# A change to a kernel

A Trainium2 kernel in Tile. Each change is traced through the code before it is run; then its result is given, and at the end why.

## The inputs

From the reference program:

~~~python
D_MODEL = 1024
BATCH = 1
SEQ = 1024
DEPTH = 1
ATT_HEADS = 8
ATT_KV_HEADS = 2
ATT_HEAD_DIM = 64
ATT_GROUP = ATT_HEADS // ATT_KV_HEADS
WINDOW = 128
ATT_BLOCK = 128
RET_HEADS = 4
RET_KEY_DIM = 128
RET_VAL_DIM = 256
RET_CHUNK = 128
D_FF = -(-8 * D_MODEL // (3 * 256)) * 256
EPS = 1e-6
ATT_Q_W = ATT_HEADS * ATT_HEAD_DIM
ATT_KV_W = ATT_KV_HEADS * ATT_HEAD_DIM
RET_QK_W = RET_HEADS * RET_KEY_DIM
RET_V_W = RET_HEADS * RET_VAL_DIM
IN_WIDTHS = (ATT_Q_W, ATT_KV_W, ATT_KV_W, RET_QK_W, RET_QK_W, RET_V_W, RET_V_W, D_MODEL, D_MODEL)
D_IN = sum(IN_WIDTHS)
kernel_name = "hybrid_swa_sink_alibi_retention_gated_swiglu"
_drawn_inputs = setup_inputs
def setup_inputs(seed: int = 0) -> dict:
    key = jax.random.key(seed)
    ks = jax.random.split(key, 16)
    f32 = jnp.float32
    def w(k, shape, fan_in):
        return jax.random.normal(k, shape, f32) * (fan_in ** -0.5)
    return {
        "x": jax.random.normal(ks[0], (BATCH, SEQ, D_MODEL), f32),
        "norm_mix": 1.0 + 0.02 * jax.random.normal(ks[1], (DEPTH, D_MODEL), f32),
        "w_in": w(ks[2], (DEPTH, D_MODEL, D_IN), D_MODEL),
        "att_sinks": 0.5 * jax.random.normal(ks[3], (DEPTH, ATT_HEADS), f32),
        "ret_gn_gain": 1.0 + 0.02 * jax.random.normal(ks[4], (DEPTH, RET_V_W), f32),
        "w_att_o": w(ks[5], (DEPTH, ATT_Q_W, D_MODEL), ATT_Q_W),
        "w_ret_o": w(ks[6], (DEPTH, RET_V_W, D_MODEL), RET_V_W),
        "w_out": w(ks[7], (DEPTH, D_MODEL, D_MODEL), D_MODEL),
        "norm_ffn": 1.0 + 0.02 * jax.random.normal(ks[8], (DEPTH, D_MODEL), f32),
        "w_gate": w(ks[9], (DEPTH, D_MODEL, D_FF), D_MODEL),
        "w_up": w(ks[10], (DEPTH, D_MODEL, D_FF), D_MODEL),
        "w_down": w(ks[11], (DEPTH, D_FF, D_MODEL), D_FF),
        "final_norm": 1.0 + 0.02 * jax.random.normal(ks[12], (D_MODEL,), f32),
    }
def setup_inputs(seed=0):
    import zlib
    import numpy as np
    out = dict(_drawn_inputs(seed))
    spreads = {}
    factors = {'norm_mix': 3.416,
     'att_sinks': 35.392,
     'ret_gn_gain': 8.0,
     'norm_ffn': 12.333,
     'final_norm': 8.352}
    for name, (base, spread) in spreads.items():
        noise = np.random.default_rng([zlib.crc32(name.encode()), seed]).standard_normal(out[name].shape)
        drawn = base * np.exp(spread * noise) if base else spread * noise
        out[name] = __import__('jax').numpy.asarray(drawn.astype(out[name].dtype))
    for name, factor in factors.items():
        out[name] = (out[name] * factor).astype(out[name].dtype)
    return out
~~~

## The kernel

This version passes the check below. Parts that the changes do not touch are left out, as marked.

~~~python
from contextlib import ExitStack
import numpy as np
import concourse.bass as bass
import concourse.tile as tile
from concourse import mybir
from concourse.masks import make_identity
from concourse._compat import with_exitstack
F32 = mybir.dt.float32
F32R = mybir.dt.float32r
AF = mybir.ActivationFunctionType
ALU = mybir.AluOpType
P = 128
S = 1024
D = 1024
FF = 2816
KD = D // P
NH = 2
HT = S // NH
NB = S // P
NF = FF // P
EPS = 1e-6
@with_exitstack
def trunk(ctx, tc, xT, gmix, gffn, ggn, gfin, sinks, w_in, w_rv, w_att_o, w_ret_o, w_out,
# ... lines 24 to 26 left out
    U_AK, U_AV, U_AQ, U_GR, U_GA, U_RQ, U_RK, U_RG = 0, 1, 2, 6, 14, 22, 26, 30
    const = ctx.enter_context(tc.tile_pool(name="const", bufs=1))
    sm = ctx.enter_context(tc.tile_pool(name="sm", bufs=3))
    up = ctx.enter_context(tc.tile_pool(name="up", bufs=NSLOT))
    wst = ExitStack()
    wp = wst.enter_context(tc.tile_pool(name="wp", bufs=4))
    dr = ctx.enter_context(tc.tile_pool(name="dr", bufs=1, space=bass.MemoryType.DRAM))
    pj = ctx.enter_context(tc.tile_pool(name="pj", bufs=4, space=bass.MemoryType.PSUM))
    pa = ctx.enter_context(tc.tile_pool(name="pa", bufs=4, space=bass.MemoryType.PSUM))
    def ut(name, dt=F32):
        return up.tile([P, HT], dt, tag="u", name=name)
    def bank(name):
        return pj.tile([P, 512], F32, tag="pj", name=name)
    def abank(name):
        return pa.tile([P, 512], F32, tag="pa", name=name)
    def cload(src, name, pool=None, dt=F32):
        t = (pool or const).tile(list(src.shape), dt, name=name)
        nc.gpsimd.dma_start(t, src)
        return t
    gmix_s = const.tile([P, KD], F32, name="gmix_s")
    nc.scalar.dma_start(gmix_s, gmix)
    ident = const.tile([P, P], F32, name="ident")
    make_identity(nc, ident)
    ones = const.tile([P, 1], F32, name="ones")
    nc.gpsimd.memset(ones, 1.0)
    mhalf = const.tile([P, 4], F32, name="mhalf")
    nc.gpsimd.memset(mhalf, -0.5)
    d_m1 = dr.tile([KD, NH, P, HT], F32, name="d_m1")
    d_gr = dr.tile([KD, NH, P, HT], F32, name="d_gr")
    d_on = dr.tile([KD, NH, P, HT], F32, name="d_on")
    d_x2 = dr.tile([KD, NH, P, HT], F32, name="d_x2")
    d_X = dr.tile([7, NF // 2, P, HT], F32, name="d_X")
    d_M = dr.tile([7, KD // 2, P, HT], F32, name="d_M")
    d_WS = dr.tile([KD // 2, 4, P, KD // 2 * P], F32, name="d_WS")
    d_S = dr.tile([2, KD // 2, P, NF // 2 * P], F32, name="d_S")
    def low(out, raw, hi, eng=None):
        (eng or nc.vector).tensor_tensor(out=out, in0=raw, in1=hi.bitcast(F32), op=ALU.subtract)
    def split(raw, hi, lo, eng=None):
        nc.scalar.copy(out=hi, in_=raw)
        low(lo, raw, hi, eng)
    def wpart(w, a, b=1024, eng=None):
        hi, lo, raw, src = w
        c = slice(a, min(b, src.shape[1]))
        nc.sync.dma_start(raw[:, c], src[:, c])
        split(raw[:, c], hi[:, c], lo[:, c], eng)
    def wload(src, name, defer=False):
        if len(src.shape) == 3:
            src = src.rearrange("p k c -> p (k c)")
        n = src.shape[1]
        raw = wp.tile([P, 1024], F32, tag="raw", name=name + "_r", bufs=2)
        hi = wp.tile([P, 1024], F32R, tag="whi", name=name + "_h")
        lo = wp.tile([P, 1024], F32R, tag="wlo", name=name + "_l")
        w = hi, lo, raw, src
        if not defer:
            wpart(w, 0)
        return w
    def mm3(ps, wh, wl, xh, xl, start, stop):
        nc.tensor.matmul(ps, lhsT=wh, rhs=xh, start=start, stop=False)
        nc.tensor.matmul(ps, lhsT=wh, rhs=xl, start=False, stop=False)
        nc.tensor.matmul(ps, lhsT=wl, rhs=xh, start=False, stop=stop)
    def proj_half(w, X, half, nk, name):
        wh, wl = w[:2]
        ps = bank(name)
        for k in range(nk):
            c = slice(k * P, (k + 1) * P)
            xh, xl = X[k][half]
            mm3(ps, wh[:, c], wl[:, c], xh, xl, k == 0, k == nk - 1)
        return ps
    def gained(src, g, name):
        hi = ut(name + "_h", F32R)
        lo = ut(name + "_l", F32R)
        nc.scalar.activation(hi, src, AF.Copy, scale=g)
        nc.vector.scalar_tensor_tensor(out=lo, in0=src, scalar=g, in1=hi.bitcast(F32), op0=ALU.mult, op1=ALU.subtract)
        return hi, lo
    def square_acc(acc, src, first, name):
        if first:
            nc.scalar.activation(acc, src, AF.Square)
        else:
            sq = ut(name)[:, :src.shape[1]]
            nc.scalar.activation(sq, src, AF.Square)
            nc.gpsimd.tensor_tensor(out=acc, in0=acc, in1=sq, op=ALU.add)
    between = []
    def tick():
        if between:
            between.pop(0)()
    def rstd_mms(accs, n, name, bank=bank):
        pss = bank(name + "_s")
        return pss, [lambda t=t, a=a, acc=acc: nc.tensor.matmul(
            pss[:, t:t + 1], lhsT=acc[:, t * P:(t + 1) * P], rhs=ones, start=a == 0, stop=a == len(accs) - 1,
            skip_group_check=True) for t in range(n // P) for a, acc in enumerate(accs)]
    def rstd_sum(accs, n, name, r=None, bank=bank):
        pss, mms = rstd_mms(accs, n, name, bank)
        for f in mms:
            f()
        return rstd_end(pss, n, name, r)
    def rstd_end(pss, n, name, r=None):
        nb = n // P
        if r is None:
            r = sm.tile([P, 4], F32, tag="rstd", name=name + "_r")[:, :nb]
        nc.vector.tensor_scalar(out=r, in0=pss[:, :nb], scalar1=1.0 / D, scalar2=EPS, op0=ALU.mult, op1=ALU.add)
        nc.gpsimd.tensor_tensor(out=r, in0=r, in1=mhalf[:, :nb], op=ALU.pow)
        return r
    def rstd_bcast(r, n, name, bank=bank):
        nb = n // P
        psb = bank(name + "_b")
        for t in range(nb):
            nc.tensor.matmul(psb[:, t * P:(t + 1) * P], lhsT=r[:, t:t + 1].broadcast_to([P, P]), rhs=ident,
                             start=True, stop=True)
        return psb[:, :n]
    xv = xT.rearrange("(k p) (h c) -> k h p c", p=P, h=NH)
    ov = outT.rearrange("(k p) c -> k p c", p=P)
    wz = const.tile([P, 256], mybir.dt.bfloat16, name="wz")
    nc.vector.memset(wz, 0.0)
    pw = abank("warm")
    for a in range(18):
        nc.tensor.matmul(pw[:, :256], lhsT=wz[:, :P], rhs=wz, start=True, stop=True)
    hT = [[None, None] for _ in range(KD)]
    bc1 = [wp.tile([P, HT], F32, name=f"bc1{a}", bufs=1) for a in range(NH)]
    rn = const.tile([P, NB], F32, name="rn")
# ... lines 146 to 150 left out
    def xload(k, half):
        t = ut(f"x{k}{half}")
        lastx[0] = nc.sync.dma_start(t, xv[k, half])
        xs[k][half] = t
        hT[k][half] = gained(t, gmix_s[:, k:k + 1], f"z{k}{half}")
    def kv_step(ps, w, k, half):
        c = slice(k * P, (k + 1) * P)
        xh, xl = hT[k][half]
        mm3(ps, w[0][:, c], w[1][:, c], xh, xl, k == 0, k == KD - 1)
    W = {}
# ... lines 161 to 163 left out
    for half in range(NH):
        pk_.append(bank(f"ak_p{half}"))
        pv_.append(abank(f"av_p{half}"))
        for k in range(KD):
            xload(k, half)
# ... lines 169 to 178 left out
            else:
                kv_step(pv_[half], wv, k, half)
                if k == 5:
                    rr = [rstd_sum([accs[0]], HT, "rs10", rn[:, 0:4], abank)]
        if half == 0:
            kv_step(pv_[half], wv, KD - 2, half)
# ... lines 185 to 199 left out
    def times_rstd(out, ps, half, scale=None):
        if scale is None:
            nc.vector.tensor_tensor(out=out, in0=ps, in1=bc1[half], op=ALU.mult)
        else:
            nc.vector.scalar_tensor_tensor(out=out, in0=ps, scalar=scale, in1=bc1[half], op0=ALU.mult, op1=ALU.mult)
    SG = {}
    def store(dst, t):
        nc.scalar.dma_start(dst, t)
    def ga_chunk(b, half):
        if half == 0:
            W["ga", b] = wload(w_in[U_GA + b], f"wga{b}")
        pg = proj_half(W["ga", b], hT, half, KD, f"ga_p{b}{half}")
        sg = ut(f"sga{b}{half}")
        times_rstd(sg, pg, half)
        nc.scalar.activation(sg, sg, AF.Sigmoid)
        SG[b, half] = sg
    with tc.tile_pool(name="kp", bufs=1) as kp:
        mask_s = cload(c_mask, "mask_s", kp, mybir.dt.int32)
        mT_s = cload(c_mT, "mT_s", kp)
        KH = [kp.tile([P, S], F32R, name=f"KH{g}") for g in range(2)]
        KL = [kp.tile([P, S], F32R, name=f"KL{g}") for g in range(2)]
        vT = []
        def kv_evac(half):
            hs = slice(half * HT, (half + 1) * HT)
            for g in range(2):
                r = slice(64 * g, 64 * g + 64)
                kd = ut(f"kd{g}{half}")
                ro = slice(64 * (1 - g), 64 * (1 - g) + 64)
                nc.vector.tensor_tensor(out=kd[r], in0=pk_[half][r], in1=bc1[half][r], op=ALU.mult)
                nc.scalar.copy(out=kd[ro], in_=kd[r])
                split(kd, KH[g][:, hs], KL[g][:, hs])
            t = ut(f"avT{half}")
            times_rstd(t, pv_[half], half)
            return t
        def v_prep(t, half):
            ps = abank(f"vn_p{half}")
            for b in range(4):
                nc.tensor.transpose(ps[:, b * P:(b + 1) * P], t[:, b * P:(b + 1) * P], ident)
            vh = ut(f"vh{half}", F32R)
            vl = ut(f"vl{half}", F32R)
            split(ps, vh, vl)
            vT.append((vh, vl))
        Q = {}
        B = {}
        att = [[None, None] for _ in range(4)]
        def q_mm(i, half):
            if half == 0:
                if i > 0:
                    W["q", i] = wload(w_in[U_AQ + i], f"waq{i}")
                B[i] = ut(f"bias{i}")
                nc.sync.dma_start(B[i][:, :256], c_bias[i])
                nc.sync.dma_start(B[i][:, 256:], c_bias0[i])
            return proj_half(W["q", i], hT, half, KD, f"aq_p{i}{half}")
        def q_evac(i, half, ps):
            t = ut(f"q{i}{half}")
            times_rstd(t, ps, half, 0.125)
            q = []
            for g in range(2):
                a = slice(64 * g, 64 * g + 64)
                o = slice(64 * (1 - g), 64 * (1 - g) + 64)
                qq = ut(f"Q{i}{half}{g}", F32R)
                nc.scalar.copy(out=qq[a], in_=t[a])
                low(qq[o], t[a], qq[a])
                q.append(qq)
            Q[i, half] = q
        def q_chunk(i, half):
            q_evac(i, half, q_mm(i, half))
        def spill_chunk(dst, unit, b, half, name):
            if half == 0:
                W[name, b] = wload(w_in[unit + b], f"w{name}{b}")
            ps = proj_half(W[name, b], hT, half, KD, f"{name}_p{b}{half}")
            t = ut(f"{name}{b}{half}")
            times_rstd(t, ps, half)
            store(dst[b, half], t)
        U = {}
        def s1(i, half, n2):
            if n2 == 0:
                U[i, half] = [sm.tile([P, 8], F32, tag=tg, name=f"{tg}{i}{half}") for tg in ("mx", "sums")] + [[]]
# ... lines 278 to 280 left out
            for m in range(2):
                nn = 2 * n2 + m
                n = 4 * half + nn
                ps = abank(f"sc{i}{n}")
                lo = P if n == 0 else 0
                for g in range(2):
                    ks = slice((n - 1) * P + lo, (n + 1) * P)
                    o = ps[:, g * 256 + lo:(g + 1) * 256]
                    lq = q[g][:, nn * P:(nn + 1) * P]
                    nc.tensor.matmul(o, lhsT=lq, rhs=KH[g][:, ks], start=True, stop=False)
                    nc.tensor.matmul(o, lhsT=lq, rhs=KL[g][:, ks], start=False, stop=True)
                pv = ps.rearrange("p (g b j) -> p g b j", g=2, b=2)
                sv = st[:, m * 256:(m + 1) * 256]
                s3 = sv.rearrange("p (g j) -> p g j", g=2)
                nc.scalar.copy(out=s3, in_=pv[:, :, 1, :])
                if n > 0:
                    nc.vector.copy_predicated(s3, mask_s.rearrange("p (g j) -> p g j", g=2), pv[:, :, 0, :])
# ... lines 298 to 306 left out
            nm = sm.tile([P, 4], F32, tag="nm", name=f"nm{i}{half}{n2}")
            es = sm.tile([P, 4], F32, tag="es", name=f"es{i}{half}{n2}")
# ... lines 309 to 324 left out
        PM = {}
        def s2(i, half, n2):
            pt = abank(f"pt{i}{half}{n2}")
            for c in range(4):
                cs = slice(c * P, (c + 1) * P)
# ... lines 330 to 341 left out
        def s3(i, half, n2):
            if n2 == 0:
                att[i][half] = ut(f"ath{i}{half}", F32R), ut(f"atl{i}{half}", F32R)
            ah, al = att[i][half]
            po = abank(f"po{i}{half}{n2}")
            for m in range(2):
                n = 4 * half + 2 * n2 + m
# ... lines 349 to 369 left out
        def fill(n=1):
            for _ in range(n):
                fills.pop(0)()
        def bc_store(half, r):
            nc.scalar.copy(out=bc1[half], in_=rstd_bcast(r, HT, f"rs1{half}", abank))
        bc_store(0, rr[0])
        pq = q_mm(0, 0)
        vt0 = kv_evac(0)
        q_evac(0, 0, pq)
        pq = q_mm(0, 1)
        r = rstd_sum([accs[1]], HT, "rs11", rn[:, 4:8], abank)
        fill()
        bc_store(1, r)
        vt1 = kv_evac(1)
        q_evac(0, 1, pq)
        after.close()
        units = [(i, h, n2) for i in range(4) for h in range(NH) for n2 in range(2)]
        for u in range(len(units) + 2):
            if u < len(units):
                s1(*units[u])
            if u == 0:
                fill()
                v_prep(vt0, 0)
            if u == 2:
                v_prep(vt1, 1)
            if 0 <= u - 1 < len(units):
                fill()
                s2(*units[u - 1])
            if u == 0 or (0 <= u - 2 < len(units)):
                if u % 2 == 0:
                    fill()
            if 0 <= u - 2 < len(units):
                s3(*units[u - 2])
        NGA = 8 - len(fills)
    rp = wst.enter_context(tc.tile_pool(name="rp", bufs=1))
    dt_s = cload(c_dt, "dt_s", rp)
    dq_s = cload(c_dq, "dq_s", rp)
    def weight_sums(m):
        a21, a22, a11, a12 = [ut(f"ws{m}{i}") for i in range(4)]
        for i, t in enumerate((a21, a22, a11, a12)):
            nc.sync.dma_start(t, w_out[m, :, i * 512:(i + 1) * 512])
        for i, (o, a, b) in enumerate(((a22, a21, a22), (a21, a21, a11), (a11, a22, a11), (a12, a11, a12))):
            nc.vector.tensor_tensor(out=o, in0=a, in1=b, op=ALU.add)
            store(d_WS[m, (0, 2, 1, 3)[i]], o)
    wo = None
    for b in range(KD):
        for half in range(NH):
# ... lines 417 to 426 left out
    RT = {}
    KSC = float(np.float32(128.0) ** np.float32(-0.5))
    def rqk_chunk(h, half, which):
        unit = {"q": U_RQ, "k": U_RK}[which] + h
        if half == 0:
            W["r" + which, h] = wload(w_in[unit], f"wr{which}{h}")
        ps = proj_half(W["r" + which, h], hT, half, KD, f"r{which}_p{h}{half}")
        t = ut(f"r{which}{h}{half}")
        times_rstd(t, ps, half, KSC if which == "k" else None)
        RT[which, h, half] = t
# ... lines 437 to 458 left out
    def r4(t):
        return t.rearrange("p (c i) -> p c i", c=4)
    def r1(h, half):
        qT, kT = RT["q", h, half], RT["k", h, half]
        pk = abank(f"pk{h}{half}")
        ps = abank(f"rs{h}{half}")
        for c in range(4):
            cs = slice(c * P, (c + 1) * P)
# ... lines 467 to 481 left out
    def vch(h, c):
        vh, vl = RT["v", h, c // 2]
        cs = slice((c % 2) * 256, (c % 2 + 1) * 256)
        return vh[:, cs], vl[:, cs]
    def r2a(h, half):
        kh, kl = RT["kn", h, half]
        for c2 in range(2):
            pst = abank(f"rst{h}{half}{c2}")
            cs_ = [c for c in (4 * half + 2 * c2, 4 * half + 2 * c2 + 1) if c < NB - 1]
            for c in cs_:
                cs = slice((c % 4) * P, (c % 4 + 1) * P)
                mm3(pst[:, (c % 2) * 256:(c % 2 + 1) * 256], kh[:, cs], kl[:, cs], *vch(h, c), True, True)
            for c in cs_:
                dst = pst[:, (c % 2) * 256:(c % 2 + 1) * 256]
                new = rp.tile([P, 256], F32, tag="state", name=f"state{h}{c}", bufs=2)
# ... lines 497 to 502 left out
                shl = rp.tile([P, 512], F32R, tag="shl", name=f"shl{h}{c}", bufs=5)
                split(new, shl[:, :256], shl[:, 256:])
                RT["sh", h, c + 1] = shl
    def r2b(h, half):
# ... lines 507 to 509 left out
        for c2 in range(2):
            pso = abank(f"ro{h}{half}{c2}")
            y = ut(f"y{h}{half}{c2}")
            mv = sm.tile([P, 2, 2], F32, tag="mv", name=f"mv{h}{half}{c2}")
            for cc in range(2):
# ... lines 515 to 518 left out
                if c > 0:
                    st = RT["sh", h, c]
                    mm3(o, qh[:, cs], ql[:, cs], st[:, :256], st[:, 256:], False, True)
            for cc in range(2):
                o = pso[:, cc * 256:(cc + 1) * 256]
                bst = sm.tile([P, 6], F32, tag="bst", name=f"bst{h}{half}{c2}{cc}")
                nc.vector.bn_stats(out=bst, in_=o)
                nc.vector.bn_aggr(out=mv[:, cc], in_=bst)
            rs = sm.tile([P, 2], F32, tag="rs2", name=f"rs2{h}{half}{c2}")
# ... lines 528 to 535 left out
    def r3(h, half):
        ys = RT["y", h, half]
        for f in range(2):
            pt = abank(f"yt{h}{half}{f}")
            for c in range(4):
                nc.tensor.transpose(pt[:, c * P:(c + 1) * P],
                                    ys[c // 2][:, (c % 2) * 256 + f * P:(c % 2) * 256 + (f + 1) * P], ident)
            t = ut(f"on{h}{f}{half}")
            nc.scalar.activation(t, pt, AF.Copy, scale=ggn_s[:, 2 * h + f:2 * h + f + 1])
            store(d_on[2 * h + f, half], t)
# ... lines 546 to 550 left out
        on = ut(f"onr{b}{half}")
# ... lines 552 to 559 left out
    def proj_chunks(h):
        c = [lambda w=w, hf=hf: rqk_chunk(h, hf, w) for w in ("q", "k") for hf in range(NH)]
        return c + [lambda c2=c2: rv_chunk(h, c2) for c2 in range(4)]
# ... lines 563 to 570 left out
        for half in range(NH):
# ... lines 572 to 585 left out
    hn = [[None, None] for _ in range(KD)]
    bc2 = [ut(f"bc2{half}") for half in range(NH)]
    accs2 = [[], []]
    x2t = [[None, None] for _ in range(KD)]
    QN = ["b11", "b21", "t2", "t3", "t4", "t1", "b22"]
    STAGES = list(zip((1, 2, 6, 7, 4, 5, 3), QN))
    held, now, lowq = [], [0], []
    MG, MW, MT = {}, {}, {}
    def m_load(b, half):
        sg = ut(f"sgr{b}{half}")
        m1 = ut(f"m1r{b}{half}")
        nc.sync.dma_start(sg, d_gr[b, half])
        nc.sync.dma_start(m1, d_m1[b, half])
        MG[b, half] = sg, m1
    def m_gate(b, half):
        nc.scalar.activation(MG[b, half][0], MG[b, half][0], AF.Sigmoid)
    def m_raw(b):
        MW[b] = fraw(w_ret_o[b].rearrange("p k c -> p (k c)"), f"wro{b}_r")
    def m_cut(b):
        MW[b] = [fsplit(MW[b][:, c:c + 512], f"wro{b}{c}") for c in (0, 512)]
    def m_mm(b, half):
        ps = bank(f"ro_p{b}{half}")
        for k in range(KD):
            wh, wl = MW[b][k // 4]
            c = slice(k % 4 * P, (k % 4 + 1) * P)
            xh, xl = ret[k][half]
            mm3(ps, wh[:, c], wl[:, c], xh, xl, k == 0, k == KD - 1)
        MT[b, half] = ps
    def four_sums(get, put, names):
        def one():
            t1, t3 = names(1), get(0, 1)
            nc.vector.tensor_tensor(out=t1, in0=get(0, 0), in1=t3, op=ALU.subtract)
            nc.vector.tensor_tensor(out=t3, in0=t3, in1=get(1, 1), op=ALU.subtract)
            put("t1", t1, 2)
            put("t3", t3, 2)
            return t1
        def two(t1):
            t2, t4 = names(2), get(1, 0)
            nc.vector.tensor_tensor(out=t2, in0=get(1, 1), in1=t1, op=ALU.add)
            nc.vector.tensor_tensor(out=t4, in0=t4, in1=t2, op=ALU.subtract)
            put("t2", t2, 2)
            put("t4", t4, 2)
        return one, two
    def m_keep(j):
        return lambda q, t, d: held.append((now[0] + d - 1, lambda: store(d_M[QN.index(q), j], t)))
    def m_evac(b, half):
        sg, m1 = MG.pop((b, half))
        nc.vector.tensor_tensor(out=sg, in0=MT[b, half], in1=sg, op=ALU.mult)
        nc.vector.tensor_tensor(out=m1, in0=m1, in1=sg, op=ALU.add)
        MT[b, half] = m1
        j = b // 2
        if (b % 2, half) != (0, 1):
            m_keep(j)({(0, 0): "b11", (1, 0): "b21", (1, 1): "b22"}[b % 2, half], m1, 1)
        if b % 2 and half:
            one, two = four_sums(lambda r, c: MT[2 * j + r, c], m_keep(j), lambda i: ut(f"m{i}s{j}"))
            two(one())
    MX = {q: [None] * (KD // 2) for q in QN}
    MR, OW, OB, N2 = {}, {}, {}, {}
    def ox_load(q, j):
        if (q, j) == ("b11", KD // 2 - 1):
            MR[q, j] = MT[KD - 2, 0]
            return
        t = ut(f"mr{q}{j}")
        nc.sync.dma_start(t, d_M[QN.index(q), j])
        MR[q, j] = t
    def ox_hi(q, j):
        hl = ut(f"M{q}{j}h", F32R), ut(f"M{q}{j}l", F32R)
        nc.scalar.copy(out=hl[0], in_=MR[q, j])
        MX[q][j] = hl
    def ox_lo(q, j):
        low(MX[q][j][1], MR.pop((q, j)), MX[q][j][0])
    def ow_raw(k, m):
        c = lambda i: w_out[m, :, i * 512:(i + 1) * 512]
        src = {1: lambda: c(2), 2: lambda: c(3), 4: lambda: c(1), 5: lambda: d_WS[m, 0], 6: lambda: d_WS[m, 1],
               7: lambda: d_WS[m, 2], 3: lambda: d_WS[m, 3]}[k]()
        t = fr.tile([P, 1024], F32, tag="fraw", name=f"or{k}{m}", bufs=4)[:, :512]
        nc.sync.dma_start(t, src)
        OW[k, m] = t
    def ow_cut(k, m):
        OW[k, m] = fsplit(OW[k, m], f"ow{k}{m}")
    def o_mm(k, q, m):
        b = {2: 1, 3: 5}.get(k, k)
        if k not in (2, 3):
            OB[b, m] = (bank if b in (1, 5) else abank)(f"o{b}_{m}")
        product(OB[b, m], OW[k, m], MX[q], k not in (2, 3), True)
    def o_x(b, half):
        t = ut(f"x2{b}{half}")
        nc.sync.dma_start(t, xv[b, half])
        x2t[b][half] = t
    def o_done(b, half, last):
        t = x2t[b][half]
        held.append((now[0] + 1, lambda: store(d_x2[b, half], t)))
        held.append((now[0] + 1, lambda: o_square(b, half, last)))
    def o_square(b, half, last):
        t, acc = x2t[b][half], accs2[half]
        if last or not acc:
            acc.append(ut(f"ssq2{b}{half}"))
            nc.scalar.activation(acc[-1], t, AF.Square)
        else:
            square_acc(acc[0], t, False, f"sq2{b}{half}")
    def o_evac(k, m):
        tt = nc.vector.tensor_tensor
        ps = OB[{2: 1, 3: 5}.get(k, k), m]
        x11, x12, x21, x22 = [x2t[2 * m + r][c] for r in range(2) for c in range(NH)]
        if k == 1:
            N2[m] = ut(f"on{m}")
            nc.scalar.copy(out=N2[m], in_=ps)
        elif k == 2:
            tt(out=x11, in0=ps, in1=x11, op=ALU.add)
            o_done(2 * m, 0, False)
        elif k == 6:
            tt(out=N2[m], in0=ps, in1=N2[m], op=ALU.subtract)
            tt(out=x12, in0=x12, in1=N2[m], op=ALU.subtract)
        elif k == 7:
            tt(out=N2[m], in0=ps, in1=N2[m], op=ALU.add)
            tt(out=x21, in0=x21, in1=N2[m], op=ALU.add)
            tt(out=x22, in0=x22, in1=N2[m], op=ALU.add)
        elif k == 4:
            tt(out=x21, in0=ps, in1=x21, op=ALU.add)
            o_done(2 * m + 1, 0, m > 1)
        elif k == 5:
            tt(out=x22, in0=x22, in1=ps, op=ALU.subtract)
            o_done(2 * m + 1, 1, False)
        else:
            tt(out=x12, in0=ps, in1=x12, op=ALU.add)
            o_done(2 * m, 1, m > 1)
    def normed(b, half):
        t = x2t[b][half]
        nc.vector.scalar_tensor_tensor(out=t, in0=t, scalar=gf_[:, b:b + 1], in1=bc2[half],
                                       op0=ALU.mult, op1=ALU.mult)
        hn[b][half] = t
    def bc2_store(half, r):
        nc.scalar.copy(out=bc2[half], in_=rstd_bcast(r, HT, f"rs2{half}"))
    NJ = KD // 2
    X7 = {q: [None] * NJ for q in ("b11", "b21", "b22", "t1", "t2", "t3", "t4")}
    def xhi(q, j, t):
        hl = ut(f"X{q}{j}h", F32R), ut(f"X{q}{j}l", F32R)
        nc.scalar.copy(out=hl[0], in_=t)
        X7[q][j] = hl
    def xlo(q, j, t):
        low(X7[q][j][1], t, X7[q][j][0])
    fst = ExitStack()
    fr = fw = fx = None
    NFILL, LEAD = 8, 6
    def wt(name):
        return fx.tile([P, HT], F32, tag="wt", name=name, bufs=NWT)
    def fraw(src, name):
        t = fr.tile([P, 1024], F32, tag="fraw", name=name, bufs=4)
        nc.sync.dma_start(t, src)
        return t
    def fsplit(src, name):
        n = src.shape[1]
        hi = fw.tile([P, 512], F32R, tag="fwh", name=name + "_h", bufs=8)[:, :n]
        lo = fw.tile([P, 512], F32R, tag="fwl", name=name + "_l", bufs=8)[:, :n]
        nc.scalar.copy(out=hi, in_=src)
        lowq.append(lambda: low(lo, src, hi))
        return hi, lo
    def lows():
        for f in lowq:
            f()
        lowq.clear()
    def fsum(a, b, name):
        t = fr.tile([P, 512], F32, tag="fsum", name=name, bufs=4)
        nc.vector.tensor_tensor(out=t, in0=a, in1=b, op=ALU.add)
        return t
    E = mybir.EngineType
    manual = ExitStack()
    manual.enter_context(tc.manual_schedule(engines={E.DVE, E.Activation, E.Pool, E.SP}))
    steps, at = [], {}
    def ahead(k, f):
        at.setdefault(max(k, 0), []).append(f)
    def open_pools():
        nonlocal fr, fw, fx
        wst.close()
        fx = fst.enter_context(tc.tile_pool(name="fx", bufs=1, reuse_waits="tile"))
        fr = fst.enter_context(tc.tile_pool(name="fr", bufs=1, reuse_waits="tile"))
        fw = fst.enter_context(tc.tile_pool(name="fw", bufs=1, reuse_waits="tile"))
    NOEVAC = lambda: None
    MW[0] = wload(w_ret_o[0], "wro0")
    MW[0] = [[x[:, c:c + 512] for x in MW[0][:2]] for c in (0, 512)]
    for b in range(KD):
        for half in range(NH):
            k = len(steps)
            ahead(k - 3, lambda b=b, half=half: m_load(b, half))
            ahead(k - 1, lambda b=b, half=half: m_gate(b, half))
            if half == 0 and b > 2:
                ahead(k - 4, lambda b=b: m_raw(b))
                ahead(k - 3, lambda b=b: m_cut(b))
            steps.append([lambda b=b, half=half: m_mm(b, half), lambda b=b, half=half: m_evac(b, half)])
    def first():
        open_pools()
        for b in (1, 2):
            m_raw(b)
        for b in (1, 2):
            m_cut(b)
        lows()
        m_evac(0, 0)
        m_evac(0, 1)
    steps[0][1], steps[1][1] = NOEVAC, first
    NM0 = len(steps)
    for si, (k, q) in enumerate(STAGES):
        for m in range(4):
            t = len(steps)
            r = max(t - LEAD - 2, NM0 - 3 + (t - NM0) // 2)
            ahead(r, lambda a=(k, m): ow_raw(*a))
            ahead(max(t - LEAD, r + 1), lambda a=(k, m): ow_cut(*a))
            if si == 0:
                ahead(NM0 - 3 + m // 3, lambda a=(q, m): ox_load(*a))
                ahead(NM0 - 2 + m // 3, lambda a=(q, m): ox_hi(*a))
                ahead(NM0 - 2 + m // 3, lambda a=(q, m): ox_lo(*a))
            if si + 1 < len(STAGES):
                nq = STAGES[si + 1][1]
                ahead(t - 3, lambda a=(nq, m): ox_load(*a))
                ahead(t - 1, lambda a=(nq, m): ox_hi(*a))
                ahead(t, lambda a=(nq, m): ox_lo(*a))
            for b, half in {2: [(0, 0)], 6: [(0, 1)], 7: [(1, 0), (1, 1)]}.get(k, []):
                ahead(t - 2, lambda b=2 * m + b, half=half: o_x(b, half))
            steps.append((lambda a=(k, q, m): o_mm(*a), lambda a=(k, m): o_evac(*a)))
    NWO = len(steps)
    def product(ps, w, xs, start, stop):
        for j, (xh, xl) in enumerate(xs):
            c = slice(j * P, (j + 1) * P)
            for i, (a, x) in enumerate(((0, xh), (0, xl), (1, xh))):
                nc.tensor.matmul(ps, lhsT=w[a][:, c], rhs=x, start=start and j == 0 and i == 0,
                                 stop=stop and j == len(xs) - 1 and i == 2, skip_group_check=True)
                tick()
    A21, A22 = slice(0, 512), slice(512, 1024)
    A11, A12 = A21, A22
    SIL, AT = {}, {}
    def keep(q, p, t, d):
        held.append((now[0] + d, lambda: store(d_X[QN.index(q), p], t)))
    def again(p):
        t = ut(f"a0{p}")
        nc.sync.dma_start(t, d_X[0, p])
        AT[p, 0, 0] = t
    def token_sums(p, i):
        if i == 0:
            AT[p] = four_sums(lambda r, c: AT[p, r, c], lambda q, t, d: keep(q, p, t, d), lambda i: wt(f"a{i}{p}"))
            AT[p, "t1"] = AT[p][0]()
        else:
            AT[p][1](AT[p, "t1"])
    class Unit:
        def __init__(self, src, name, p, gate):
            self.src, self.name, self.p, self.gate, self.s = src, name, p, gate, {}
        def raw(self, key):
            c = slice(0, 1024) if key[:2] == "ra" else slice(1024, 2048)
            self.s[key] = fraw(self.src[:, c], f"{self.name}_{key}")
        def cut(self, key, src):
            self.s[key] = fsplit(src, f"{self.name}_{key}")
        def add(self, key, a, b):
            self.s[key] = fsum(a, b, f"{self.name}_{key}")
        def done(self, r, c, t):
            if self.gate:
                s = ut(f"fs{self.p}{r}{c}") if (r, c) == (0, 0) else t
                nc.scalar.activation(s, t, AF.Silu)
                SIL[self.p, r, c] = s
            else:
                s = SIL.pop((self.p, r, c))
                nc.vector.tensor_tensor(out=s, in0=t, in1=s, op=ALU.mult)
                AT[self.p, r, c] = s
                if (r, c) == (1, 1) and 2 * self.p < NFILL:
                    held.append((now[0], lambda: again(self.p)))
                if (r, c) != (0, 1):
                    keep({(0, 0): "b11", (1, 1): "b22", (1, 0): "b21"}[r, c], self.p, s, 3)
                else:
                    for i in range(2):
                        held.append((now[0] + 1 + i, lambda i=i: token_sums(self.p, i)))
        def mm(self, k):
            s, n = self.s, self.name
            get = {1: bank, 6: abank, 7: abank, 5: bank, 4: abank}.get(k)
            b = {2: 1, 3: 5}.get(k, k)
            if get:
                s["b", k] = get(f"{n}_{k}")
            w, q = {1: ("a11", "b11"), 2: ("a12", "b21"), 3: ("w4", "b22"), 4: ("a22", "t4"), 5: ("w1", "t1"),
                    6: ("w2", "t2"), 7: ("w3", "t3")}[k]
            product(s["b", b], s[w], X7[q], k not in (2, 3), True)
        def evac(self, k):
            s, n = self.s, self.name
            tt = nc.vector.tensor_tensor
            if k == 1:
                s["p1"] = ut(n + "_p1")
                nc.scalar.copy(out=s["p1"], in_=s["b", 1])
            elif k == 2:
                self.done(0, 0, s["b", 1])
            elif k == 6:
                s["n"] = s["p1"]
                tt(out=s["n"], in0=s["b", 6], in1=s["p1"], op=ALU.subtract)
            elif k == 7:
                s["m"] = wt(n + "_m")
                tt(out=s["m"], in0=s["n"], in1=s["b", 7], op=ALU.add)
            else:
                r, c = {5: (1, 1), 4: (1, 0), 3: (0, 1)}[k]
                t = ut(f"{n}_c{k}")
                if k == 5:
                    tt(out=t, in0=s["m"], in1=s["b", 5], op=ALU.subtract)
                elif k == 4:
                    tt(out=t, in0=s["m"], in1=s["b", 4], op=ALU.add)
                else:
                    tt(out=t, in0=s["b", 5], in1=s["n"], op=ALU.subtract)
                self.done(r, c, t)
        def prep(self, k, rb):
            s = self.s
            if k == 1:
                self.cut("a11", s[rb][:, A11])
            elif k == 2:
                self.cut("a12", s[rb][:, A12])
            elif k == 6:
                self.cut("w2", s["s2"])
            elif k == 7:
                self.cut("w3", s["s3"])
            elif k == 5:
                self.cut("w1", s["s1"])
            elif k == 4:
                self.cut("a22", s["ra"][:, A22])
            else:
                self.cut("w4", s["s4"])
        def sums(self, k, rb):
            s = self.s
            if k == 1:
                self.add("s1", s["ra"][:, A21], s["ra"][:, A22])
            elif k == 2:
                self.add("s2", s["s1"], s[rb][:, A11])
            elif k == 3:
                self.add("s3", s["ra"][:, A21], s[rb][:, A11])
            else:
                self.add("s4", s["s2"], s[rb][:, A12])
    units = [Unit(w[p], f"f{k}{p}", p, k == "g") for p in range(NF // 2) for w, k in ((w_gate, "g"), (w_up, "u"))]
    fsteps = []
    for i in range(NFILL):
        fsteps.append((units[i], 1))
        if i > 0:
            fsteps.append((units[i - 1], 2))
    fsteps.append((units[NFILL - 1], 2))
    for i, u in enumerate(units):
        fsteps += [(u, k) for k in ((6, 7, 5, 4, 3) if i < NFILL else (1, 6, 2, 7, 5, 4, 3))]
    for k, (u, q) in enumerate(fsteps, NWO):
        steps.append((lambda u=u, q=q: u.mm(q), lambda u=u, q=q: u.evac(q)))
        full = u not in units[:NFILL]
        rb = "rb" if full else "rc"
        if q == 1:
            ahead(k - LEAD - 3, lambda u=u: u.raw("rb"))
            if full:
                ahead(k - LEAD - 2, lambda u=u: u.raw("ra"))
                for d, i in ((1, 1), (0, 2), (-1, 3), (-3, 4)):
                    ahead(k - LEAD - d, lambda u=u, i=i: u.sums(i, "rb"))
        if q == 6 and not full:
            ahead(k - LEAD - 4, lambda u=u: u.raw("ra"))
            ahead(k - LEAD - 3, lambda u=u: u.raw("rc"))
            for d, i in ((2, 1), (1, 2), (0, 3), (-2, 4)):
                ahead(k - LEAD - d, lambda u=u, i=i: u.sums(i, "rc"))
        ahead(k - LEAD, lambda u=u, q=q, rb=rb: u.prep(q, "rb" if q in (1, 2) else rb))
    class Items:
        def __init__(self):
            self.l, self.due, self.i = [], [], 0
        def add(self, f):
            self.l.append(f)
        def split(self, q, j, t, d=2):
            n = len(self.l)
            self.due += [(n + d - 1, lambda: xhi(q, j, t())), (n + d + 1, lambda: xlo(q, j, t()))]
        def take(self, n):
            for _ in range(n):
                for f in [f for i, f in self.due if i <= self.i]:
                    f()
                self.due = [(i, f) for i, f in self.due if i > self.i]
                if self.l:
                    self.l.pop(0)()
                self.i += 1
    def tt2(out, name, a, b, op):
        out[0] = ut(name) if name else a()
        nc.vector.tensor_tensor(out=out[0], in0=a(), in1=b(), op=op)
    late0, late1 = Items(), Items()
    for b in range(KD):
        late0.add(lambda b=b: normed(b, 0))
        late0.split("b21" if b % 2 else "b11", b // 2, lambda b=b: hn[b][0])
    T = [[[None] for _ in range(5)] for _ in range(NJ)]
    for j in range(NJ):
# ... lines 962 to 980 left out
    NG, NM = NF // 2, KD // 2
    PIECES = [range(0, 4), range(4, 8), range(8, 11)]
    ND = len(steps)
    XD = {q: [None] * NG for q in QN}
    XR, DW, DB, SB = {}, {}, {}, {}
# ... lines 986 to 988 left out
    def x_load(q, j):
        if (q, j) == ("b11", NG - 1):
            XR[q, j] = AT[j, 0, 0]
            return
        t = ut(f"r{q}{j}")
        nc.sync.dma_start(t, d_X[QN.index(q), j])
        XR[q, j] = t
    def x_hi(q, j):
        hl = ut(f"D{q}{j}h", F32R), ut(f"D{q}{j}l", F32R)
        nc.scalar.copy(out=hl[0], in_=XR[q, j])
        XD[q][j] = hl
    def x_lo(q, j):
        low(XD[q][j][1], XR.pop((q, j)), XD[q][j][0])
    def dw_raw(k, m, pc):
        js = PIECES[pc]
        n = len(js) * P
        c = slice(js[0] * P, js[0] * P + n)
        a = fr.tile([P, 1024], F32, tag="fraw", name=f"dr{k}{m}{pc}", bufs=4)
        src = {1: [W11], 2: [W12], 6: [d_S[0], W11], 7: [W21, W11], 4: [W22], 5: [d_S[0]], 3: [d_S[1], W12]}[k]
        for i, w in enumerate(src):
            nc.sync.dma_start(a[:, i * 512:i * 512 + n], w[m, :, c])
        r = [a[:, i * 512:i * 512 + n] for i in range(len(src))]
        DW[k, m, pc] = r
    def dw_sum(k, m, pc):
        r = DW[k, m, pc]
        c = slice(PIECES[pc][0] * P, (PIECES[pc][-1] + 1) * P)
        for i in range(1, len(r)):
            t = fr.tile([P, 512], F32, tag="fsum", name=f"dt{k}{m}{pc}{i}", bufs=4)[:, :len(PIECES[pc]) * P]
            nc.vector.tensor_tensor(out=t, in0=r[0], in1=r[i], op=ALU.add)
            r[0] = t
            if k == 6:
                held.append((now[0] + 1, lambda t=t: store(d_S[1, m, :, c], t)))
    def s1_raw(m, pc):
        js = PIECES[pc]
        n = len(js) * P
        c = slice(js[0] * P, js[0] * P + n)
        a = fr.tile([P, 1024], F32, tag="fraw", name=f"ds{m}{pc}", bufs=4)
        for i, w in enumerate((W21, W22)):
            nc.sync.dma_start(a[:, i * 512:i * 512 + n], w[m, :, c])
        DW["s1", m, pc] = a, n, c
    def s1_sum(m, pc):
        a, n, c = DW.pop(("s1", m, pc))
        t = a[:, :n]
        nc.vector.tensor_tensor(out=t, in0=a[:, :n], in1=a[:, 512:512 + n], op=ALU.add)
        held.append((now[0] + 1, lambda: store(d_S[0, m, :, c], t)))
    def dw_cut(k, m, pc):
        r = DW.pop((k, m, pc))[0]
        SB[k, m, pc] = fsplit(r, f"dw{k}{m}{pc}")
    def d_mm(k, q, m, pc, cs):
        b = {2: 1, 3: 5}.get(k, k)
        if pc == 0 and k not in (2, 3):
            DB[b, m] = (bank if b in (1, 5) else abank)(f"d{b}_{m}")
        xs_ = [(h[:, cs], l[:, cs]) for h, l in (XD[q][j] for j in PIECES[pc])]
        product(DB[b, m][:, cs], SB[k, m, pc], xs_, pc == 0 and k not in (2, 3), pc == 2)
    def x2load(b, half):
        t = ut(f"y{b}{half}")
        nc.sync.dma_start(t, d_x2[b, half])
        x2[b][half] = t
    N_, acc3 = {}, [None, None]
    def d_square(t, half):
        if acc3[half] is None:
            acc3[half] = ut(f"ssq3{half}")
            square_acc(acc3[half], t, True, "")
        else:
            square_acc(acc3[half], t, False, f"sq3{half}")
    def later_square(t, half):
        held.append((now[0] + 1, lambda: d_square(t, half)))
    def d_evac(k, m, cs):
# ... lines 1057 to 1059 left out
        if k == 1:
            N_[m] = ut(f"dn{m}")
            nc.scalar.copy(out=N_[m], in_=ps)
        elif k == 2:
            tt(out=x11, in0=ps, in1=x11, op=ALU.add)
            later_square(x11, 0)
        elif k == 6:
            tt(out=N_[m], in0=ps, in1=N_[m], op=ALU.subtract)
            tt(out=x12, in0=x12, in1=N_[m], op=ALU.subtract)
        elif k == 7:
            tt(out=N_[m], in0=ps, in1=N_[m], op=ALU.add)
            tt(out=x21, in0=x21, in1=N_[m], op=ALU.add)
            tt(out=x22, in0=x22, in1=N_[m], op=ALU.add)
        elif k == 4:
            tt(out=x21, in0=ps, in1=x21, op=ALU.add)
            later_square(x21, 0)
        elif k == 5:
            tt(out=x22, in0=x22, in1=ps, op=ALU.subtract)
            later_square(x22, 1)
        else:
            tt(out=x12[:, cs], in0=ps[:, cs], in1=x12[:, cs], op=ALU.add)
            if cs == FULL:
                later_square(x12, 1)
            else:
                sq = ut(f"sq3l{m}{cs.start}")[:, :256]
                nc.scalar.activation(sq, x12[:, cs], AF.Square)
                sq3.setdefault(cs.start, []).append(sq)
    FULL, LOW, HIGH = slice(0, HT), slice(0, 256), slice(256, HT)
    sq3 = {}
    for si, (k, q) in enumerate(STAGES):
        runs = [(m, FULL) for m in range(NM)]
        if k == 3:
            runs = [(0, FULL), (1, FULL), (2, LOW), (3, LOW), (2, HIGH), (3, HIGH)]
        for ri, (m, cs) in enumerate(runs):
            for pc in range(3):
                t = len(steps)
                i = 3 * ri + pc
                if cs != HIGH:
                    ahead(t - LEAD - 2, lambda a=(k, m, pc): dw_raw(*a))
                    ahead(t - LEAD - 1, lambda a=(k, m, pc): dw_sum(*a))
                    ahead(t - LEAD, lambda a=(k, m, pc): dw_cut(*a))
                if si + 1 < len(STAGES) and i < NG:
                    nq = STAGES[si + 1][1]
                    ahead(t - 2, lambda a=(nq, i): x_load(*a))
                    ahead(t + 0, lambda a=(nq, i): x_hi(*a))
                    ahead(t + 1, lambda a=(nq, i): x_lo(*a))
                if pc == 0:
                    for b, half in {2: [(0, 0)], 6: [(0, 1)], 7: [(1, 0), (1, 1)]}.get(k, []):
                        ahead(t - 1, lambda b=2 * m + b, half=half: x2load(b, half))
                steps.append((lambda a=(k, q, m, pc, cs): d_mm(*a),
                              (lambda a=(k, m, cs): d_evac(*a)) if pc == 2 else lambda: None))
    for i in range(3 * NM):
        ahead(ND - 60 + 4 * i, lambda a=(i // 3, i % 3): s1_raw(*a))
        ahead(ND - 58 + 4 * i, lambda a=(i // 3, i % 3): s1_sum(*a))
    for j in range(NG):
        ahead(ND - 6 + j // 3, lambda j=j: x_load("b11", j))
        ahead(ND - 5 + j // 3, lambda j=j: x_hi("b11", j))
        ahead(ND - 4 + j // 3, lambda j=j: x_lo("b11", j))
    def finish(psb, half, cs, bs, post=held):
        n = cs.stop - cs.start
        o = ut(f"o{bs[0]}{half}{cs.start}").rearrange("p (b c) -> p b c", c=n)
        for d, b in enumerate(bs):
            nc.vector.scalar_tensor_tensor(out=o[:, d], in0=x2[b][half][:, cs], scalar=gfin_s[:, b:b + 1],
                                           in1=psb, op0=ALU.mult, op1=ALU.mult)
        f = lambda: out_dma(nc.sync, o, half, cs, bs)
        if post is None:
            f()
        else:
            post.append((now[0] + 1, f))
    def out_dma(eng, o, half, cs, bs):
        step = bs[1] - bs[0] if len(bs) > 1 else 1
        c0 = half * HT + cs.start
        eng.dma_start(ov[bs[0]:bs[-1] + 1:step, :, c0:c0 + cs.stop - cs.start].rearrange("b p c -> p b c"), o[:, :len(bs)])
    pre, post = {}, {}
    def stats(k, accs, n, name, use, bank=bank, gap=1):
        box = []
        def q():
            box.append(rstd_mms(accs(), n, name, bank))
            between.extend(box[0][1])
        def e():
            while between:
                tick()
            box.append(rstd_end(box[0][0], n, name))
        pre.setdefault(k, []).append(q)
        post.setdefault(k, []).append(e)
        post.setdefault(k + gap, []).append(lambda: use(box[1]))
    stats(NM0 + 21, lambda: accs2[0], HT, "rs20", lambda r: bc2_store(0, r))
    stats(NWO + 1, lambda: accs2[1], HT, "rs21", lambda r: bc2_store(1, r))
    fin = []
    def fin_half0(r):
        psb = rstd_bcast(r, HT, "rs30", abank)
        fin.extend([lambda b=b: finish(psb, 0, FULL, [b]) for b in range(KD)])
    def fin_low(r):
        psb = rstd_bcast(r, 256, "rs31", abank)
        fin.extend([lambda b=b: finish(psb, 1, LOW, [b, b + 2]) for b in (0, 1, 4, 5)])
    NL = len(steps)
    K4 = ND + 5 * 12
    stats(K4 + 3, lambda: [acc3[0]], HT, "rs30", fin_half0, abank)
    stats(NL - 5, lambda: [acc3[1][:, LOW]] + sq3[0], 256, "rs31", fin_low, abank)
    for k, (mm, evac) in enumerate(steps):
        now[0] = k
        lows()
        for f in at.get(k, []):
            f()
        for f in pre.get(k, []):
            f()
        mm()
        evac()
        for f in post.get(k, []):
            f()
        if k >= NM0 + 22:
            late0.take(3)
        if k >= NWO + 2:
            late1.take(3)
        if fin and (k >= NL - 4 or k % 2):
            fin.pop(0)()
        due = [f for d, f in held if d <= k]
        held[:] = [(d, f) for d, f in held if d > k]
        for f in due:
            f()
    n = 256
    ys = {}
    for b in (3, 5, 7):
        y = ut(f"fy{b}")[:, :n]
        nc.scalar.activation(y, x2[b][1][:, HIGH], AF.Copy, scale=gfin_s[:, b:b + 1])
        ys[b] = y
    nb = n // P
    sqs = [acc3[1][:, HIGH]] + sq3[256]
    pss = [abank(f"rs3l{t}") for t in range(nb)]
    r = sm.tile([P, 4], F32, tag="rstd", name="rs3l_r")[:, :nb]
    for a, acc in enumerate(sqs):
        for t in range(nb):
            nc.tensor.matmul(pss[t][:, :1], lhsT=acc[:, t * P:(t + 1) * P], rhs=ones,
                             start=a == 0, stop=a == len(sqs) - 1)
    for t in range(nb):
        nc.vector.tensor_scalar(out=r[:, t:t + 1], in0=pss[t][:, :1], scalar1=1.0 / D, scalar2=EPS,
                                op0=ALU.mult, op1=ALU.add)
    nc.gpsimd.tensor_tensor(out=r, in0=r, in1=mhalf[:, :nb], op=ALU.pow)
    for f in fin:
        f()
    for _, f in held:
        f()
    psb = rstd_bcast(r, n, "rs3l", abank)
    rb = ut("rb3")[:, :n]
    nc.scalar.copy(out=rb, in_=psb)
    finish(psb, 1, HIGH, [0, 2], None)
    finish(psb, 1, HIGH, [4, 6], None)
    finish(psb, 1, HIGH, [1], None)
    for bs in ([3], [5, 7]):
        o = ut(f"o3l{bs[0]}").rearrange("p (b c) -> p b c", b=2)
        for d, b in enumerate(bs):
            nc.gpsimd.tensor_tensor(out=o[:, d], in0=ys[b], in1=rb, op=ALU.mult)
        out_dma(nc.scalar, o, 1, HIGH, bs)
    manual.close()
    fst.close()
NSLOT = 70
NWT = 4
def _consts():
    i = np.arange(P)[:, None]
    j = np.arange(P)[None, :]
    dist = np.where(j <= i, i - j, i + P - j)
    bias = np.zeros((4, P, 2, P), np.float32)
    bias0 = np.zeros((4, P, 2, P), np.float32)
    for a in range(4):
        for g in range(2):
            slope = 2.0 ** -(4 * g + a + 1)
            bias[a, :, g] = -slope * dist
            bias0[a, :, g] = np.where(j <= i, -slope * dist, -1e30)
    mask = np.broadcast_to((j > i)[:, None, :], (P, 2, P)).astype(np.int32)
    mT = np.stack([(j >= i), (j < i)], 1).astype(np.float32)
    dt = np.zeros((P, 4, P), np.float32)
    dq = np.zeros((P, 4, P), np.float32)
    dk = np.zeros((P, 4), np.float32)
    idx = np.arange(P, dtype=np.float64)
    for h in range(4):
        lg = np.log(1.0 - 2.0 ** (-5.0 - h))
        diff = idx[None, :] - idx[:, None]
        dt[:, h] = np.where(diff >= 0, np.exp(lg * np.maximum(diff, 0.0)), 0.0)
        dq[:, h] = np.exp(lg * (idx + 1.0))[None, :]
        dk[:, h] = np.exp(lg * (P - 1.0 - idx))
    return bias.reshape(4, P, 256), bias0.reshape(4, P, 256), mask.reshape(P, 256), mT, dt, dq, dk
def _units(w, cols):
    k = w.shape[0] // P
    n = w.shape[1] // cols
    return w.reshape(k, P, n, cols).transpose(2, 1, 0, 3)
def _quads(w):
    k, n = w.shape[0] // (2 * P), w.shape[1] // (2 * P)
    q = w.reshape(k, 2, P, n, 2, P).transpose(3, 2, 4, 1, 0, 5)[:, :, ::-1]
    return q.reshape(n, P, 4 * k * P)
def _half_units(w, cols):
    u = _units(w, cols)
    n, _, k, _ = u.shape
    return u.reshape(n, P, 2, k // 2, cols).transpose(0, 2, 1, 3, 4)
def _layout(i):
    f = {k: np.asarray(v) for k, v in i.items()}
    W = f["w_in"][0]
    off = np.cumsum([0, 512, 128, 128, 512, 512, 1024, 1024, 1024, 1024])
    aq, ak, av, rq, rk, rv, rg, ga, gr = [W[:, off[n]:off[n + 1]] for n in range(9)]
# ... lines 1258 to 1278 left out
def kernel(**inputs):
    import concourse.bacc as bacc
    from concourse.bass_utils import run_bass_kernel_spmd
    nc = bacc.Bacc("TRN2", target_bir_lowering=False, num_devices=1)
    arrays, args = {}, []
    for name, a in _layout(inputs).items():
        a = np.ascontiguousarray(a)
        arrays[f"in_{name}_dram"] = a
        args.append(nc.dram_tensor(f"in_{name}_dram", a.shape, mybir.dt.from_np(a.dtype), kind="ExternalInput").ap())
    out = nc.dram_tensor("out_0_dram", (D, S), F32, kind="ExternalOutput").ap()
# ... lines 1289 to 1294 left out
~~~

## The check

Each version is built for the chip and then run in the instruction-level simulator with its race detector on. The run must end, and the outputs must be finite and agree with the reference within bounds. A version can fail by a data race, a semaphore race, a deadlock, NaN or inf, wrong values, a read of memory that it has not written, or a refusal by the build. The simulator fills memory that was never written with NaN and refuses most reads of bytes that still belong to an earlier tile. Tile gives a tile its slot at its first write; tiles of one tag take their slots in the order in which the code first writes them, while other ready work may be reordered; a deadlock over slots is found when the kernel is built. The race detector takes semaphore waits and drains, with what follows from them, as order. Queue order serves between TensorE's matmuls and transposes, except in the row-tile case below; on another engine it does not order a compute instruction's write after an earlier compute instruction's read, whatever the distance. It also counts as data races, when nothing orders them, two engines on one PSUM bank and 32-partition quadrant, reads included; two matmuls from different row tiles of one tiling mode into one bank and quadrant; and two Pool instructions in which different Q7 cores both read or both write the same 16 partitions, the cores being counted from each operand's start partition. A wait on an engine's compute instruction covers its earlier compute instructions. Most reads of SBUF or PSUM bytes last written under another tensor's name are refused, padding included.

## Change 1, to the kernel above

~~~diff
--- before.py
+++ after.py
@@ -702,13 +702,13 @@
             tt(out=x22, in0=x22, in1=N2[m], op=ALU.add)
         elif k == 4:
             tt(out=x21, in0=ps, in1=x21, op=ALU.add)
-            o_done(2 * m + 1, 0, m > 1)
+            o_done(2 * m + 1, 0, False)
         elif k == 5:
             tt(out=x22, in0=x22, in1=ps, op=ALU.subtract)
             o_done(2 * m + 1, 1, False)
         else:
             tt(out=x12, in0=ps, in1=x12, op=ALU.add)
-            o_done(2 * m, 1, m > 1)
+            o_done(2 * m, 1, False)
     def normed(b, half):
         t = x2t[b][half]
         nc.vector.scalar_tensor_tensor(out=t, in0=t, scalar=gf_[:, b:b + 1], in1=bc2[half],
@@ -1143,8 +1143,8 @@
         pre.setdefault(k, []).append(q)
         post.setdefault(k, []).append(e)
         post.setdefault(k + gap, []).append(lambda: use(box[1]))
-    stats(NM0 + 21, lambda: accs2[0], HT, "rs20", lambda r: bc2_store(0, r))
-    stats(NWO + 1, lambda: accs2[1], HT, "rs21", lambda r: bc2_store(1, r))
+    stats(NM0 + 22, lambda: accs2[0], HT, "rs20", lambda r: bc2_store(0, r))
+    stats(NWO + 2, lambda: accs2[1], HT, "rs21", lambda r: bc2_store(1, r))
     fin = []
     def fin_half0(r):
         psb = rstd_bcast(r, HT, "rs30", abank)
@@ -1167,9 +1167,9 @@
         evac()
         for f in post.get(k, []):
             f()
-        if k >= NM0 + 22:
+        if k >= NM0 + 23:
             late0.take(3)
-        if k >= NWO + 2:
+        if k >= NWO + 3:
             late1.take(3)
         if fin and (k >= NL - 4 or k % 2):
             fin.pop(0)()
~~~

### Trace

1. Hunks in diff order.
 - `o_evac`, k=4 and k=3: `last` becomes False. For m=2,3 the square goes to a temporary `sq2…` (tag "u") and a Pool add into `acc[0]`, where a separate `ssq2…` tile was kept before.
 - `stats` for `rs20` and `rs21` move from `NM0 + 21` and `NWO + 1` to `NM0 + 22` and `NWO + 2`. This shifts the first writes of `rs20_s`, `rs20_b`, `rs21_s`, `rs21_b` (tag "pj", 4 PSUM slots) and of `bc2[0]`, `bc2[1]`.
 - The main loop starts `late0.take(3)` at NM0+23 and `late1.take(3)` at NWO+3.

2. Step numbers. `STAGES` has k = 1,2,6,7,4,5,3 with four steps each. Relative to NM0, k=4 is 16..19, k=5 is 20..23, k=3 is 24..27, and NWO is 28.

3. Is the accumulator complete when `accs()` is read? `o_done` holds `o_square` for `now[0] + 1`. The k=4, m=3 evacuation at step 19 therefore squares at the end of step 20, and `rs20` reads at step 22. For half 1 the last square comes at the end of step 28, and `rs21` reads at step 30. With `last` False, `accs2[0]` holds one tile. `square_acc` adds on Pool with `nc.gpsimd.tensor_tensor(out=acc, in0=acc, in1=sq, op=ALU.add)`, all operands in SBUF and legal. The sum is the same eight squares, and Tile tracks the dependences.

4. Tag "u" slots. Each square still makes one tile: `sq2` replaces `ssq2`, with a shorter life. Half 0 then holds one accumulator to step 22 in place of three to step 21. No growth appears there.

5. Does `late0` still fill `X7["b11"]` before step NWO? Item b=6 has its high part due at index 8 and its low part at index 10. Three indices per step from step 23 give 9..11 at step 26, before 28. `b21` finishes at index 11, also step 26. Lines 962 to 980 are left out, so the whole length of `late1` cannot be counted.

6. PSUM tag "pj": who holds its four slots near step 22? `o_mm` takes `bank` for k=5, giving `o5_0`..`o5_3` at steps 20..23. For k=3, `b = {2: 1, 3: 5}.get(k, k)` accumulates into the same `OB[5, m]`, whose last read is `tt(out=x12, in0=ps, in1=x12, op=ALU.add)` at steps 24..27. So each `o5_m` lives to step 24+m.

7. Order before the change: `o5_0` (20), `o5_1` and `rs20_s` (21), `o5_2` (22), `rs20_b` (post of 22), `o5_3` (23). `rs20_s` is freed by `rstd_end` in step 21. `rs20_b` is thus the fourth live tile and is freed by the copy in `bc2_store`, after which `o5_3` takes a slot.

8. Order after the change: `o5_0`, `o5_1`, `o5_2`, then `rs20_s` through a tick inside step 22. That is four live. `rstd_end` in the post of 22 frees `rs20_s`, and `o5_3` takes that slot at step 23. In the post of 23, `bc2_store(0, r)` calls `rstd_bcast` with the default `bank`, needing a fifth slot while `o5_0`..`o5_3` all live.

9. Can a slot come free anyway? The earliest is `o5_0`, after the k=3 products of step 24 and the VectorE add that follows. Step 24 opens no new "pj" tile. The operands of its matmuls are issued by step 23 or by `lows()` at its start. The VectorE add is an obstacle.

10. VectorE order. In step 23, after the post, `late0.take(3)` issues `normed(0,0)` and its fellows, reading `in1=bc2[half]`. Under the manual schedule these stand ahead of step 24's add on VectorE. `normed` waits for `nc.scalar.copy(out=bc2[half], …)`. That copy waits for the `rs20_b` matmuls, those for a "pj" slot, the slot for `o5_0`'s last read, and that read for `normed`. The cycle closes.

11. Half 1, briefly: `rs21_s` and `rs21_b` move among the `f…_1` banks at NWO+2 and NWO+3. k=2 at NWO+2 ends unit 0's bank, so no second cycle is needed to decide.

12. Weighing: arithmetic and SBUF lifetimes hold. The slot cycle on "pj" is certain from the fixed VectorE order and is met when slots are assigned, before any value is computed. The forecast is a deadlock found at build.

Verdict before the run: it deadlocks (chance of passing: 4 in 100).

### Result

The version deadlocked.

~~~text
DeadlockException: Deadlock detected!
Tile fg2_rb_7760 (needed by I-7761, InstDMACopy from kernel.py::734) is waiting for a slot of tag 'fraw' of pool 'fr' (bufs=4); all of that tag's slots are held by fg0_rb_7538, fg1_rb_7621, fu0_rb_7568, fu1_rb_7688.
Tile rs20_b_7668 (needed by I-7669, InstMatmult from kernel.py::133) is waiting for a slot of tag 'pj' of pool 'pj' (bufs=4); all of that tag's slots are held by o5_0_7570, o5_1_7596, o5_2_7624, o5_3_7654.
If the tiles on a line above must be live at the same time, raise bufs= for their tag or give some of them another tag.
  line 1289, in kernel: with tile.TileContext(nc) as tc:
~~~

## Trying a fix

Steps 8 and 10 found it: rs20_b_7668, needed by I-7669, wants a fifth pj slot while o5_0 to o5_3 hold all four. The fg2_rb_7760 line on fraw follows: fg0_rb_7538 is released only by cuts queued behind the stalled VectorE work.

~~~diff
--- before.py
+++ after.py
@@ -716,5 +716,5 @@
         hn[b][half] = t
     def bc2_store(half, r):
-        nc.scalar.copy(out=bc2[half], in_=rstd_bcast(r, HT, f"rs2{half}"))
+        nc.scalar.copy(out=bc2[half], in_=rstd_bcast(r, HT, f"rs2{half}", abank))
     NJ = KD // 2
     X7 = {q: [None] * NJ for q in ("b11", "b21", "b22", "t1", "t2", "t3", "t4")}
~~~

The four pa slots are idle here: o4_3 is evacuated at NM0+19 and abank is next used for a k=6 unit at NWO+16. Both broadcasts fit, while rs20_s stays the fourth pj tile and leaves before o5_3. No SBUF tile is added. The remaining risk is a second slot fault in tag u, whose count rests partly on left-out lines; tracing did already reach its end, so late1 fills its operands. Chance of passing: 91 in 100.

The patched version passed the check.

The pass confirms that `abank` for `rs20_b` clears the `pj` wait, and the `fraw` wait went with it; the patched version was not run on a chip. The patch cures the fault for the check and gives up no part of the change. Half 1 moves too, untested alone. "so late1 fills its operands" rested on left-out lines: a finished trace shows that the tuples exist, not that each low part is written in time.

## Why change 1 failed

A tag has a fixed number of slots, its `bufs`; each live tile holds one of them, and a slot changes hands only after the last use of its old tile. The message states the slot wait; the lifetimes and the fixed VectorE order come from the code.

Before the change the half 0 broadcast came in step 22, ahead of the fourth k=5 bank, so its release waited for nothing of step 24.

On a chip. The build stops while the instructions are being ordered, so no program exists and nothing reaches a chip.

The trace in hindsight. The forecast of a deadlock was right. Steps 6 to 8 decided it by the count of live `pj` tiles, and step 10 named a VectorE ring that fits the code, though the message prints only the slot waits.

Recounted: k=5 at 20..23, k=3 at 24..27, NWO at 28; the half 0 squares end at step 20, the half 1 squares at 28; the last `b11` and `b21` high parts are due at indices 8 and 9, the low parts at 10 and 11, all by step 26.

Step 5 left the length of `late1` open because its lines are not printed; the patched version passes with `late1.take(3)` as the change left it. Step 11 holds for half 1: at NWO+3 two unit banks and the broadcast would make three live `pj` tiles, so that half did not need the move. The `fraw` wait was not foreseen in the trace, and the pass shows no second cause behind it.

To carry over. When a tile's first write is moved, count the live tiles of its tag at the new place. If no slot is free there, check whether the last use that would free one waits, through data, another slot or the fixed order of an engine, for work that needs the new tile.
